# A gated linear recurrence layer followed by a multi-head retention layer

A Trainium2 kernel in Tile, and a series of changes to it. Each change is traced through the code, then its result is given.

The kernel runs two residual layers over 2048 tokens of width 1024: a gated linear recurrence in four channel groups and four token blocks, then retention over four heads and eight token blocks. Most float32 matmul operands are split into a high and a low part, and for most such pairs TensorE forms three products in PSUM. ScalarE applies the table functions and makes the high parts, VectorE makes the low parts and runs the scan, and GpSimd does some elementwise products and stores. Intermediate results y0, x1, h1T and y1, and the split inputs xs, pass through DRAM tiles. Semaphores come from tracked tile accesses, tags have fixed slot counts, and the loads on the sync queue and many ScalarE and VectorE instructions are pinned in program order.

## The inputs

The reference program's inputs, by name, type and shape:

~~~text
x: float32 [1, 2048, 1024]
norm_pre: float32 [2, 1024]
norm_post: float32 [2, 1024]
lru_w_in: float32 [1, 1024, 3072]
lru_conv_w: float32 [1, 4, 1536]
lru_conv_b: float32 [1, 1536]
lru_w_a: float32 [1, 16, 96, 96]
lru_b_a: float32 [1, 1536]
lru_w_x: float32 [1, 16, 96, 96]
lru_b_x: float32 [1, 1536]
lru_lambda: float32 [1, 1536]
lru_w_out: float32 [1, 1536, 1024]
ret_w_in: float32 [1, 1024, 6144]
ret_w_out: float32 [1, 2048, 1024]
~~~

## The kernel

This version passes the check below.

~~~python
import math
from contextlib import ExitStack
import concourse.bass as bass
import concourse.tile as tile
from concourse import mybir
from concourse.masks import make_identity
F32 = mybir.dt.float32
F32R = mybir.dt.float32r
I32 = mybir.dt.int32
AF = mybir.ActivationFunctionType
ALU = mybir.AluOpType
PSUM = bass.MemoryType.PSUM
P = 128
T = 2048
D = 1024
KC = D // P
DR = 1536
NCH = DR // P
NG = 4
TB = 512
NB = T // TB
CW = 4
NH = 4
VH = 512
C = 128
BR = 256
NBR = T // BR
CPB = BR // C
RMS_EPS = 1e-6
GN_EPS = 1e-5
LG = [math.log(1.0 - 2.0 ** (-5.0 - h)) for h in range(NH)]
PASSES = ((0, 0), (0, 1), (1, 0))
class Pool:
    def __init__(self, k, name, tags, side="left"):
        self.ctx = k.tc.tile_pool(name=name, bufs=1, side=side, reuse_waits="tile")
        self.pool = self.ctx.__enter__()
        self.k = k
        self.bufs = {t: b for t, _, _, b in tags}
        self.ready = {t: self.pool.tile(list(sh), dt, tag=t, name=k.uid(t), bufs=b) for t, sh, dt, b in tags}
    def close(self):
        self.ctx.__exit__(None, None, None)
    def tile(self, tag, shape, dt=F32):
        n = 1
        for d in shape[1:]:
            n *= d
        t = self.ready.pop(tag, None)
        if t is None or t.dtype != dt:
            t = self.pool.tile([P, n], dt, tag=tag, name=self.k.uid(tag), bufs=self.bufs[tag])
        v = t[: shape[0], :n]
        if len(shape) > 2:
            names = "abcd"[: len(shape) - 1]
            v = v.rearrange("p (%s) -> p %s" % (" ".join(names), " ".join(names)),
                            **{c: d for c, d in zip(names[1:], shape[2:])})
        return v
class Ordered:
    def __init__(self, engine, tc):
        self.engine, self.tc = engine, tc
    def __getattr__(self, name):
        f = getattr(self.engine, name)
        def call(*a, **kw):
            ins = f(*a, **kw)
            self.tc.keep_in_program_order(ins)
            return ins
        return call
class Kernel:
    def __init__(self, nc, tc, ctx, weights):
        self.nc, self.tc, self.ctx = nc, tc, ctx
        self.va, self.aa = Ordered(nc.vector, tc), Ordered(nc.scalar, tc)
        self.n = 0
        self.lastpe = None
        self.ps = ctx.enter_context(tc.tile_pool(name="ps", bufs=8, space=PSUM))
        self.const = ctx.enter_context(tc.tile_pool(name="const", bufs=1))
        self.wpool = Pool(self, "wpool", (("pad", (P, 24), F32, 1), ("wraw", (P, 1024), F32, 2), ("w", (P, 1024), F32R, 16)))
        self.weights, self.wraw = list(weights), []
        self.ident = self.const.tile([P, P], F32, tag="ident", name="ident")
        make_identity(nc, self.ident)
        self.ones = self.const.tile([P, P], F32, tag="ones", name="ones")
        nc.vector.memset(self.ones, 1.0)
    def uid(self, s):
        self.n += 1
        return f"{s}_{self.n}"
    def pe(self, ins):
        if self.lastpe is not None:
            self.tc.add_manual_dep(ins.ins, self.lastpe.name,
                                   mybir.DependencyInfo(mybir.DependencyClass.NoSync, mybir.DependencyReason.DATA),
                                   reason="order")
        self.lastpe = ins.ins
    def mm(self, out, lhsT, rhs, start, stop):
        self.pe(self.nc.tensor.matmul(out, lhsT, rhs, start=start, stop=stop))
    def transpose(self, out, src):
        self.pe(self.nc.tensor.transpose(out, src, self.ident))
    def load(self, dst, src):
        self.tc.keep_in_program_order(self.nc.sync.dma_start(dst, src))
    def tiny(self, s, n=1, bufs=4):
        return self.const.tile([P, n], F32, tag=f"{s}{n}", name=self.uid(s), bufs=bufs)
    def bank(self, shape, s="ps"):
        n = 1
        for d in shape[1:]:
            n *= d
        t = self.ps.tile([P, 512], F32, tag="ps", name=self.uid(s))
        v = t[: shape[0], :n]
        if len(shape) == 3:
            v = v.rearrange("p (a b) -> p a b", b=shape[2])
        return v
    def kept(self, ins, keep=True):
        if keep:
            self.tc.keep_in_program_order(ins)
    def split(self, hi, lo, raw, keep=False):
        self.kept(self.nc.scalar.activation(hi, raw, AF.Copy), keep)
        self.kept(self.nc.vector.tensor_tensor(lo, raw, hi.bitcast(F32), ALU.subtract), keep)
    def fetch(self, n, pool=None, tag="wraw"):
        while len(self.wraw) < n and self.weights:
            raw = (pool or self.wpool).tile(tag, (P, 1024))
            self.load(raw, self.weights.pop(0))
            self.wraw.append(raw)
    def weight(self, pool=None, tag="w", shape=(P, 1024), keep=True, ahead=2, tiles=None):
        self.fetch(1)
        pool = pool or self.wpool
        hi, lo = tiles or [pool.tile(tag, (P, 1024), F32R) for _ in range(2)]
        self.split(hi, lo, self.wraw.pop(0), keep)
        self.fetch(ahead)
        if len(shape) == 3:
            hi, lo = [t.rearrange("p (k c) -> p k c", c=shape[2]) for t in (hi, lo)]
        return hi, lo
    def rsqrt(self, out, z, n=1, v=None):
        v = v or self.nc.vector
        y, t, zh = self.tiny("rsy", n), self.tiny("rst", n), self.tiny("rsz", n)
        v.tensor_scalar(y.bitcast(I32), z.bitcast(I32), -0.5, 1597463007.0, ALU.mult, ALU.add)
        v.tensor_scalar(zh, z, -0.5, None, ALU.mult)
        for k in range(3):
            if n == 1:
                v.scalar_tensor_tensor(t, y, y, zh, ALU.mult, ALU.mult)
            else:
                v.tensor_tensor(t, y, y, ALU.mult)
                v.tensor_tensor(t, t, zh, ALU.mult)
            v.scalar_tensor_tensor(out if k == 2 else y, t, 1.5, y, ALU.add, ALU.mult)
    def decay_coeffs(self, lam, scratch):
        nc = self.nc
        buf = scratch.tile("c", (P, TB))
        tl = {}
        def t(s, dt=F32):
            tl[s] = buf[:, len(tl) * 16 : len(tl) * 16 + NCH]
            return tl[s] if dt == F32 else tl[s].bitcast(dt)
        ts, tt, stt = nc.vector.tensor_scalar, nc.vector.tensor_tensor, nc.vector.scalar_tensor_tensor
        z, n, r, p = t("z"), t("n"), t("r"), t("p")
        magic = 12582912.0
        stt(z, lam, -1.0, lam, ALU.mult, ALU.max)
        ts(z, z, 87.0, None, ALU.min)
        ts(n, z, 1.4426950408889634, magic, ALU.mult, ALU.add)
        ts(n, n, magic, None, ALU.subtract)
        ln2hi = 0.693359375
        ln2lo = math.log(2.0) - ln2hi
        stt(r, n, ln2hi, z, ALU.mult, ALU.subtract)
        stt(r, n, ln2lo, r, ALU.mult, ALU.add)
        ts(p, r, 1.0 / 40320.0, None, ALU.mult)
        for c in (5040.0, 720.0, 120.0, 24.0, 6.0, 2.0, 1.0):
            stt(p, p, 1.0 / c, r, ALU.add, ALU.mult)
        ts(p, p, 1.0, None, ALU.add)
        w = t("w", I32)
        ts(w, n, -8388608.0, 127.0 * 8388608.0, ALU.mult, ALU.add)
        e = t("e")
        tt(e, p, w.bitcast(F32), ALU.mult)
        d = t("d")
        ts(d, e, 2.0, None, ALU.add)
        nc.vector.reciprocal(d, d)
        s, q = t("s"), t("q")
        tt(s, e, d, ALU.mult)
        tt(q, s, s, ALU.mult)
        u = t("u")
        ts(u, q, 1.0 / 19.0, None, ALU.mult)
        for c in (17.0, 15.0, 13.0, 11.0, 9.0, 7.0, 5.0, 3.0):
            stt(u, u, 1.0 / c, q, ALU.add, ALU.mult)
        stt(u, u, 1.0, s, ALU.add, ALU.mult)
        m = t("m")
        ts(m, lam, -1.0, 0.0, ALU.mult, ALU.max)
        stt(u, u, 2.0, m, ALU.mult, ALU.add)
        kt = self.const.tile([P, NCH], F32, tag="kt", name="kt")
        ke = self.const.tile([P, NCH], F32, tag="ke", name="ke")
        ts(kt, u, 4.0, None, ALU.mult)
        ts(ke, u, -8.0, None, ALU.mult)
        return kt, ke
    def small(self, src, s, queue=None):
        t = self.const.tile(list(src.shape), F32, tag=s, name="c_" + s)
        queue.dma_start(t, src) if queue else self.load(t, src)
        return t
    def rglru(self, x, xT, gain, conv_w, conv_b, gate_w, b_a, b_x, lam, y0):
        nc, aa = self.nc, self.aa
        pool = self.p1 = Pool(self, "p1", (("c", (P, TB), F32, 18), ("ri", (P, 2 * TB), F32, 4),
                                           ("c2", (P, 2 * TB), F32R, 4),
                                           ("gw", (96, 768), F32R, 2), ("dg", (P, P), F32, 2), ("sc", (P, TB), F32, NB),
                                           ("u", (P, TB + CW - 1), F32, 3)))
        px = self.px = Pool(self, "p1x", (("xp", (P, 4 * TB), F32R, 4), ("xr", (P, 1024), F32, 2), ("pad", (P, 24), F32, 1)), "right")
        self.halo, self.last = [None] * 3, [None] * 3
        steps = [(g, b) for g in range(NG) for b in range(NB)]
        self.xsrc = [xT[b, j] for b in range(NB) for j in range(4)]
        self.xraw, self.xnext = [], [(g, b, j) for g, b in steps for j in range(4)]
        self.xs = [[self.tc.dram_tile([P, 4 * TB], F32, name=f"xs_{b}_{j}") for j in range(4)] for b in range(NB)]
        self.gain = self.small(gain, "gain0")
        cw, cb, lam, ba, bx = (self.small(a, t, nc.gpsimd) for a, t in
                               ((conv_w, "cw"), (conv_b, "cb"), (lam, "lam"), (b_a, "ba"), (b_x, "bx")))
        def gates(g):
            raw = pool.tile("ri", (96, 8, 96))
            self.load(raw, gate_w[g])
            gw = [pool.tile("gw", (96, 8, 96), F32R) for _ in range(2)]
            self.split(gw[0], gw[1], raw, True)
            return gw
        w, xp, spill = [], [], []
        for i in range(6):
            spare = (pool, "ri") if i in (2, 3) else ()
            self.fetch(1, *spare)
            if i < 4:
                self.fetch_x(1, *spare)
            w.append(self.weight(shape=(P, KC, P), keep=True, ahead=0))
            if i < 4:
                xp.append(self.x_piece(0, spill))
        stats = [self.row_stats(x, 0, [(pool, "c2")] * 4)]
        gw = gates(0)
        self.fetch_x(2)
        for dst, src in spill:
            self.load(dst, src)
        rows1 = [(self.wpool, "wraw")] * 4
        kt, ke = self.decay_coeffs(lam, pool)
        sc = [pool.tile("sc", (P, TB)) for _ in range(NB)]
        early, tail = [], None
        for n, (g, b) in enumerate(steps):
            final = n + 1 == len(steps)
            def rows(i):
                aa.activation(sc[i], self.row_scale(*stats[i]), AF.Copy)
            mm = self.rglru_gemm(w[:3], xp, n == 0, (lambda: rows(1)) if n == 1 else None)
            if n == 0:
                mg = self.rglru_gemm(w[3:], xp, False, lambda: rows(0))
            us = self.rglru_u(b, mm, sc[b])
            if tail:
                tail.products()
            if n > 0:
                mg = self.rglru_gemm(w[3:], xp, False, (lambda: (rows(2), rows(3))) if n == 1 else None)
            nxt = Tail(self, g, b, gw, ba, bx, kt, ke, y0)
            if final:
                break
            new = []
            if b == 1:
                self.fetch(2)
            if n == 0:
                new += [self.x_piece(2) for _ in range(2)]
                stats.append(self.row_stats(x, 1, rows1))
                nxt.conv(0, us[0], cw, cb)
                new.append(self.x_piece(2))
                nxt.conv(1, us[1], cw, cb)
                new.append(self.x_piece(2))
                nxt.conv(2, us[2], cw, cb)
                nxt.gate(mg, sc[b])
                nxt.pieces()
                nxt.silu()
                both = self.row_stats(x, 2, [(pool, "ri")] * 4 + [(self.wpool, "wraw")] * 4)
                stats += [both, (both[0], 4)]
            else:
                for j in range(3):
                    nxt.conv(j, us[j], cw, cb)
                nxt.pieces()
                if b == 1:
                    early = [self.weight() for _ in range(2)]
                if b == 3:
                    early += [self.weight() for _ in range(2)]
                tail.tanh()
                tail.exp()
                if b == 3:
                    early.append(self.weight())
                tail.decay()
                new.append(self.x_piece(2))
                tail.sqrt()
                for j in range(3):
                    tail.scan(j)
                    new.append(self.x_piece(2))
                if b == 3:
                    early.append(self.weight())
                nxt.gate(mg, sc[b])
                nxt.silu()
            tail, xp = nxt, new
            if b == 3:
                w = [[t.rearrange("p (k c) -> p k c", c=P) for t in e] for e in early]
            if b == 0 and n > 0:
                gw = tail.gw = gates(g)
        px.close()
        self.py = Pool(self, "p2y", (("yp", (P, 1024), F32R, 8), ("yr", (P, 1024), F32, 2), ("pad", (P, 24), F32, 1)), "right")
        self.yraw = []
        self.ysrc = [(y0[b], 4 * m, o) for b in range(NB) for o in (0, 256) for m in range(3)]
        self.fetch_y(2)
        for j in range(3):
            nxt.conv(j, us[j], cw, cb)
        nxt.pieces()
        early += [self.weight() for _ in range(2)]
        tail.tanh()
        tail.exp()
        self.pcs = [[self.y_piece(True)]]
        early += [self.weight()]
        tail.decay()
        tail.sqrt()
        self.pcs[0].append(self.y_piece(True))
        for j in range(3):
            tail.scan(j)
        nxt.products()
        early += [self.weight() for _ in range(3)]
        nxt.gate(mg, sc[b])
        self.pcs[0].append(self.y_piece(True))
        return early, nxt
    def fetch_x(self, n, pool=None, tag="xr"):
        while len(self.xraw) < n and self.xsrc:
            raw = (pool or self.px).tile(tag, (P, 2, TB))
            self.load(raw, self.xsrc.pop(0))
            self.xraw.append(raw)
    def x_piece(self, ahead, later=None):
        g, b, j = self.xnext.pop(0)
        both = self.px.tile("xp", (P, 4 * TB), F32R)
        hi, lo = [both[:, 2 * TB * i : 2 * TB * i + 2 * TB].rearrange("p (c t) -> p c t", t=TB) for i in range(2)]
        if g > 0:
            self.load(both.bitcast(F32), self.xs[b][j])
            return hi, lo
        self.fetch_x(1)
        raw = self.xraw.pop(0)
        for c in range(2):
            k = 2 * j + c
            gk = self.gain[:, k : k + 1]
            self.aa.activation(hi[:, c], raw[:, c], AF.Copy, scale=gk)
        for c in range(2):
            k = 2 * j + c
            gk = self.gain[:, k : k + 1]
            self.va.scalar_tensor_tensor(lo[:, c], raw[:, c], gk, hi[:, c].bitcast(F32), ALU.mult, ALU.subtract)
        if later is None:
            self.nc.gpsimd.dma_start(self.xs[b][j], both.bitcast(F32))
        else:
            later.append((self.xs[b][j], both.bitcast(F32)))
        self.fetch_x(ahead)
        return hi, lo
    def row_stats(self, x, b, homes):
        n = len(homes)
        sq, z, rs = self.tiny("sq", n), self.tiny("z", n), self.tiny("rs", n)
        for i, (pool, tag) in enumerate(homes):
            xn = pool.tile(tag, (P, D))
            self.load(xn, x[b * TB + i * P : b * TB + (i + 1) * P, :])
            self.aa.activation(xn, xn, AF.Square, accum_out=sq[:, i : i + 1])
        self.va.tensor_scalar(z, sq, 1.0 / D, RMS_EPS, ALU.mult, ALU.add)
        self.rsqrt(rs, z, n, self.va)
        return rs, 0
    def row_scale(self, rs, at):
        rbc = self.bank([P, TB], "rbc")
        for i in range(TB // P):
            dg = self.p1.tile("dg", (P, P))
            self.va.tensor_scalar(dg, self.ident, rs[:, at + i : at + i + 1], None, ALU.mult)
            self.mm(rbc[:, i * P : (i + 1) * P], self.ones, dg, start=True, stop=True)
        return rbc
    def rglru_gemm(self, tiles, xp, arrival=False, between=None):
        out = [self.bank([P, TB], "mm") for _ in tiles]
        order = [(k, i) for k in range(KC) for i in range(3)]
        if arrival:
            order.sort(key=lambda e: max(e[0] // 2, e[1]))
        for m, (k, i) in enumerate(order):
            if m == 19 and between:
                between()
            for n, (a, c) in enumerate(PASSES):
                self.mm(out[i], tiles[i][a][:, k, :], xp[k // 2][c][:, k % 2, :],
                        start=(k == 0 and n == 0), stop=(k == KC - 1 and n == 2))
        return out
    def rglru_u(self, b, mm, scale):
        v = self.va
        us = []
        for j in range(3):
            u = self.p1.tile("u", (P, TB + CW - 1))
            v.tensor_tensor(u[:, CW - 1 :], mm[j], scale, ALU.mult)
            if b == 0:
                v.memset(u[:, : CW - 1], 0.0)
            else:
                v.tensor_copy(u[:, : CW - 1], self.halo[j])
            if b < NB - 1:
                self.halo[j] = self.tiny("halo", CW - 1, 6)
                v.tensor_copy(self.halo[j], u[:, TB:])
            us.append(u)
        return us
    def product(self, o, w, piece, ks, K, halves=False):
        order = [(k, i) for i in range(2) for k in ks] if halves else [(k, i) for k in ks for i in range(2)]
        for k, i in order:
            for n, (a, c) in enumerate(PASSES):
                self.mm(o[i], piece(k, c), w[k][a][:, 512 * i : 512 * i + 512],
                        start=(k == 0 and n == 0), stop=(k == K - 1 and n == 2))
    def post_norm(self, res, o, gpost, xres, dst, keep=False):
        nc = self.nc
        sq = self.tiny("psq", 2, 2)
        for i in range(2):
            self.kept(nc.scalar.activation(res[:, 512 * i : 512 * i + 512], o[i], AF.Square, accum_out=sq[:, i : i + 1]), keep)
        z, rs = self.tiny("pz"), self.tiny("prs")
        self.kept(nc.vector.tensor_tensor(z, sq[:, 0:1], sq[:, 1:2], ALU.add), keep)
        nc.vector.tensor_scalar(z, z, 1.0 / D, RMS_EPS, ALU.mult, ALU.add)
        self.rsqrt(rs, z)
        for i in range(2):
            sl = slice(512 * i, 512 * i + 512)
            nc.vector.scalar_tensor_tensor(res[:, sl], o[i], rs, gpost[:, sl], ALU.mult, ALU.mult)
            nc.vector.tensor_tensor(res[:, sl], res[:, sl], xres[:, sl], ALU.add)
        nc.gpsimd.dma_start(dst, res)
    def last_norm(self, res, junk, o, gpost, xres, dst):
        nc = self.nc
        sq = self.tiny("psq", 2, 2)
        halves = [slice(0, 512), slice(512, 1024)]
        for i, sl in enumerate(halves):
            nc.scalar.activation(junk[:, sl], o[i], AF.Square, accum_out=sq[:, i : i + 1])
            nc.vector.tensor_tensor(res[:, sl], o[i], gpost[:, sl], ALU.mult)
        z, rs = self.tiny("pz"), self.tiny("prs")
        nc.vector.tensor_tensor(z, sq[:, 0:1], sq[:, 1:2], ALU.add)
        nc.vector.tensor_scalar(z, z, 1.0 / D, RMS_EPS, ALU.mult, ALU.add)
        self.rsqrt(rs, z)
        for sl, queue in zip(halves, (nc.sync, nc.scalar)):
            nc.vector.scalar_tensor_tensor(res[:, sl], res[:, sl], rs, xres[:, sl], ALU.mult, ALU.add)
            queue.dma_start(dst[:, sl], res[:, sl])
    def rows(self, t, src):
        self.load(t, src.partition_broadcast(P))
        return t
    def fetch_y(self, n):
        while len(self.yraw) < n and self.ysrc:
            src, c, t = self.ysrc.pop(0)
            raw = self.py.tile("yr", (P, 4, 256))
            self.load(raw, src[c : c + 4, :, t : t + 256].rearrange("k p t -> p k t"))
            self.yraw.append(raw)
    def y_piece(self, keep=False):
        self.fetch_y(2)
        hi, lo = [self.py.tile("yp", (P, 4, 256), F32R) for _ in range(2)]
        self.split(hi, lo, self.yraw.pop(0), keep)
        self.fetch_y(2)
        return hi, lo
    def out0(self, w, tail, y0, gpost, gpre, x, x1, h1T, begin):
        nc = self.nc
        pending, o, done = [], {}, {}
        def piece(t):
            pcs, s = self.pcs[t // 2], t % 2
            return lambda k, c: pcs[k // 4][c][:, k % 4, s * P : s * P + P]
        def upto(t, k):
            if t not in o:
                o[t] = [self.bank([P, 512], "o") for _ in range(2)]
            self.product(o[t], w, piece(t), range(done.get(t, 0), k), NCH)
            done[t] = k
        tail.tanh()
        tail.exp()
        tail.decay()
        tail.sqrt()
        tail.silu()
        self.pcs.append([self.y_piece(True)])
        for j in range(3):
            tail.scan(j)
        upto(0, 8)
        upto(1, 8)
        upto(2, 4)
        upto(3, 4)
        self.p1.close()
        m = self.common = Pool(self, "common", tuple((f"m{i}", (P, 1024), F32, n) for i, n in enumerate((2, 2, 2, 2, 1, 3))))
        pw = Pool(self, "p2w", (("pad", (P, 1024), F32, 1), ("w2", (P, 1024), F32R, 8)))
        gpost, gpre = self.rows(m.tile("m4", (P, D)), gpost), self.rows(m.tile("m5", (P, D)), gpre)
        w2 = [pw.tile("w2", (P, 1024), F32R) for _ in range(8)]
        w += [self.weight(keep=False, tiles=w2[i : i + 2]) for i in (0, 2, 4, 6)]
        for q in range(NBR):
            for s in range(2):
                t, t0 = 2 * q + s, q * 256 + s * P
                xr = m.tile("m0", (P, D))
                self.load(xr, x[t0 : t0 + P, :])
                upto(t, NCH)
                if q + 1 == NBR and s == 1:
                    pw.close()
                    self.py.close()
                    then = self.retention_start(h1T, *begin)
                for _ in range((0, 0, 1, 1, 2)[t] if t < 5 else 1):
                    self.to_channels(*pending.pop(0), keep=t + 1 == 2 * NBR)
                if t == 13:
                    self.fetch(4, m, "m5")
                if s == 1:
                    if q == 0:
                        self.pcs[1] += [self.y_piece() for _ in range(2)]
                    elif q + 1 < NBR:
                        self.pcs.append([self.y_piece() for _ in range(3)])
                if t + 1 == 2 * NBR:
                    then[1].w += [self.first_weight(i) for i in range(4, 6)]
                res = m.tile("m1", (P, D))
                self.post_norm(res, o.pop(t), gpost, xr, x1[q][s], t + 1 == 2 * NBR)
                h = m.tile("m2", (P, D))
                sq, z, rs = self.tiny("nsq"), self.tiny("nz"), self.tiny("nrs")
                nc.scalar.activation(h, res, AF.Square, accum_out=sq)
                nc.vector.tensor_scalar(z, sq, 1.0 / D, RMS_EPS, ALU.mult, ALU.add)
                self.rsqrt(rs, z)
                nc.vector.scalar_tensor_tensor(h, res, rs, gpre, ALU.mult, ALU.mult)
                pending.append((h, h1T[q][:, :, s * P : s * P + P]))
        return then, pending[0]
    def to_channels(self, h, dst, keep=False):
        ht = self.common.tile("m3", (P, KC, P))
        for i in range(2):
            tp = self.bank([P, 4, P], "tp")
            for k in range(4):
                kk = 4 * i + k
                self.transpose(tp[:, k, :], h[:, kk * P : kk * P + P])
            self.kept(self.nc.scalar.activation(ht[:, 4 * i : 4 * i + 4, :], tp, AF.Copy), keep)
        self.nc.gpsimd.dma_start(dst, ht)
    def head_weight(self, i, ahead=2):
        args = () if i < 8 else (self.p3, "w3")
        return self.weight(*args, shape=(P, 2, 512) if i >= 4 else (P, KC, P), ahead=ahead)
    def first_weight(self, i):
        w = self.head_weight(i, 2 if i > 7 else 0)
        if i < 6:
            self.fetch(4, *((self.common, "m5") if i in (2, 3) else ()))
        return w
    def retention_start(self, h1T, cos, sin, mask, dec):
        self.p3 = Pool(self, "p3", (("hp", (P, 2 * BR), F32R, 8), ("w3", (P, 1024), F32R, 8)))
        self.p3r = Pool(self, "p3r", (("rotB", (P, 2 * BR), F32, 1), ("rotA", (P, 2 * BR), F32, 2),
                                      ("qp", (P, 1024), F32R, 2), ("kp", (P, 2 * BR), F32R, 4), ("mask", (P, C), F32, 1),
                                      ("cos", (P, BR), F32, 2), ("sin", (P, BR), F32, 2), ("hr", (P, 1024), F32, 2), ("pad", (P, 24), F32, 1)), "right")
        def block(h, q, w):
            return Block(self, h, q, w, h1T, cos, sin, mask)
        blk = block(0, 0, [])
        blk.load()
        blk.w += [self.first_weight(i) for i in range(3)]
        blk.split(True)
        blk.w.append(self.first_weight(3))
        self.dec = self.small(dec, "dec")
        return block, blk
    def retention(self, then, pending, y1):
        block, blk = then
        work, w = iter(()), blk.w
        w += [self.first_weight(i) for i in range(6, 12)]
        for h in range(NH):
            for q in range(NBR):
                end, final = q == NBR - 1, h == NH - 1
                nxt, nblk = [], None
                last = end and final
                for n, _ in enumerate(blk.project()):
                    for _ in range((1, 2, 1, 1, 1, 1, 1, 2, 0, 0)[n] if last else 1):
                        next(work, None)
                    if pending and n == 6:
                        self.to_channels(*pending)
                        pending = None
                    if end and not final and n >= 2:
                        nxt.append(self.head_weight(n - 2))
                    if q == 0 and h > 0 and 2 <= n < 6:
                        w.append(self.head_weight(6 + n))
                    if n == 4 and not last:
                        nblk = block(h + end, 0 if end else q + 1, nxt if end else w)
                        nblk.load()
                    if last:
                        if n == 2:
                            raw = [self.p3r.tile("hr", (P, 8, P)) for _ in range(2)]
                            self.out1_load(y1, 0, raw)
                        if n == 4:
                            ybuf = [self.wpool.tile("w", (P, 8, P), F32R) for _ in range(4)]
                            self.split(ybuf[0], ybuf[1], raw[0])
                        if n == 5:
                            self.split(ybuf[2], ybuf[3], raw[1])
                        nxt += [self.weight() for _ in range((0, 0, 0, 0, 0, 0, 2, 1, 2, 1)[n])]
                        if n == 7:
                            work = blk.attend(y1)
                        if n >= 7:
                            for _ in range((1, 3, 1)[n - 7]):
                                next(work)
                if nblk:
                    nblk.split()
                    for _ in work:
                        pass
                    work = blk.attend(y1)
                    blk = nblk
                if end:
                    w = nxt
        self.work, self.ybuf = work, ybuf
        return w
    def out1_load(self, y1, t, raw):
        q, s = divmod(t, 2)
        for m in range(2):
            self.load(raw[m], y1[q][:, s, 8 * m : 8 * m + 8, :])
    def out1(self, w, y1, gpost, x1, out):
        self.p3.close()
        m, n = self.common, T // P
        left = Pool(self, "p4", (("yr", (P, 1024), F32, 2), ("w4", (P, 1024), F32R, 10)))
        o = [self.bank([P, 512], "o") for _ in range(2)]
        def weights(c0, c1, pool=left, tag="w4"):
            for c in range(c0, c1):
                w.append(self.weight(pool, tag, ahead=0))
                self.fetch(4, *((left, "yr") if c in (8, 9) else ()))
        def piece(buf):
            return lambda k, c: buf[2 * (k // 8) + c][:, k % 8, :]
        def first(c0, c1):
            self.product(o, w, piece(self.ybuf), range(c0, c1), 16)
        self.fetch(4, left, "yr")
        weights(6, 8)
        first(0, 3)
        next(self.work)
        next(self.work)
        weights(8, 10)
        first(3, 8)
        for _ in self.work:
            pass
        self.p3r.close()
        right = Pool(self, "p4r", (("yp", (P, 1024), F32R, 4), ("w5", (P, 1024), F32R, 4), ("pad", (P, 24), F32, 1)), "right")
        weights(10, 11)
        weights(11, 12, m, "m3")
        weights(12, 13, m, "m5")
        first(8, 11)
        weights(13, 14, m, "m2")
        weights(14, 16, right, "w5")
        gpost = self.rows(m.tile("m4", (P, D)), gpost)
        first(11, 16)
        ybuf = [self.ybuf, [right.tile("yp", (P, 8, P), F32R) for _ in range(4)]]
        for t in range(n):
            if t > 0:
                o = [self.bank([P, 512], "o") for _ in range(2)]
                self.product(o, w, piece(ybuf[t % 2]), range(16), 16, t == n - 1)
            if t + 1 < n:
                raw = [left.tile("yr", (P, 8, P)) if t else m.tile("m0", (P, 8, P)) for _ in range(2)]
                self.out1_load(y1, t + 1, raw)
                buf = ybuf[(t + 1) % 2]
                for i in range(2):
                    self.split(buf[2 * i], buf[2 * i + 1], raw[i])
            xr = m.tile("m0", (P, D))
            self.load(xr, x1[t // 2][t % 2])
            dst = out[t * P : t * P + P, :]
            if t + 1 < n:
                self.post_norm(m.tile("m1", (P, D)), o, gpost, xr, dst)
            else:
                self.last_norm(m.tile("m1", (P, D)), m.tile("m1", (P, D)), o, gpost, xr, dst)
        right.close()
        left.close()
        m.close()
class Tail:
    def __init__(self, k, g, b, gw, ba, bx, kt, ke, y0):
        self.k, self.nc, self.pool, self.g, self.b, self.gw = k, k.nc, k.p1, g, b, gw
        self.ba, self.bx, self.kt, self.ke, self.y0 = ba, bx, kt, ke, y0
        self.xc, self.xcp = [], []
        self.xd = self.pool.tile("c2", (96, 2, TB), F32R)
    def conv(self, j, u, cw, cb):
        k, ch = self.k, 3 * self.g + j
        v = self.pool.tile("c", (P, TB))
        k.va.tensor_scalar(v, u[:, :TB], cw[:, ch, 0:1], cb[:, ch : ch + 1], ALU.mult, ALU.add)
        for t in range(1, CW):
            k.va.scalar_tensor_tensor(v, u[:, t : t + TB], cw[:, ch, t : t + 1], v, ALU.mult, ALU.add)
        self.xc.append(v)
    def pieces(self):
        k = self.k
        for j in range(3):
            vp = self.pool.tile("c2", (P, 2, TB), F32R)
            k.split(vp[:, 0], vp[:, 1], self.xc[j], True)
            self.nc.gpsimd.dma_start(self.xd[32 * j : 32 * j + 32].bitcast(F32), vp[96:128].bitcast(F32))
            self.xcp.append(vp)
    def products(self):
        nc, pool, k = self.nc, self.pool, self.k
        ri = self.ri = [pool.tile("ri", (P, 2, TB)) for _ in range(3)]
        rd = pool.tile("ri", (96, 2, TB))
        banks = [k.bank([96, TB], "gt") for _ in range(4)]
        for i, j in enumerate((3, 0, 1, 2)):
            src = self.xd if j == 3 else self.xcp[j][:96]
            dst = rd if j == 3 else ri[j][:96]
            for e, bias in ((0, self.ba), (1, self.bx)):
                o = banks[(2 * i + e) % 4]
                for n, (a, c) in enumerate(PASSES):
                    k.mm(o, self.gw[a][:, 4 * e + j, :], src[:, c, :], start=(n == 0), stop=(n == 2))
                k.aa.activation(dst[:, e, :], o, AF.Sigmoid, bias=bias[:, 4 * self.g + j : 4 * self.g + j + 1])
            if j == 3:
                for m in range(3):
                    k.aa.dma_start(ri[m][96:128], rd[32 * m : 32 * m + 32])
    def gate(self, mg, scale):
        self.sg = [self.pool.tile("c", (P, TB)) for _ in range(3)]
        for j in range(3):
            self.k.va.tensor_tensor(self.sg[j], mg[j], scale, ALU.mult)
    def silu(self):
        for j in range(3):
            self.k.aa.activation(self.sg[j], self.sg[j], AF.Silu)
    def tanh(self):
        self.tt = [self.pool.tile("c", (P, TB)) for _ in range(3)]
        for j in range(3):
            ch = 3 * self.g + j
            self.k.aa.activation(self.tt[j], self.ri[j][:, 0, :], AF.Tanh, scale=self.kt[:, ch : ch + 1])
    def exp(self):
        self.ee = [self.pool.tile("c", (P, TB)) for _ in range(3)]
        for j in range(3):
            ch = 3 * self.g + j
            self.k.aa.activation(self.ee[j], self.ri[j][:, 0, :], AF.Exp, scale=self.ke[:, ch : ch + 1])
    def decay(self):
        for j in range(3):
            h, e = self.tt[j], self.ee[j]
            i = self.ri[j][:, 1, :]
            self.nc.gpsimd.tensor_tensor(i, i, self.xc[j], ALU.mult)
            self.k.va.scalar_tensor_tensor(e, e, 1.0, h, ALU.add, ALU.mult)
            self.k.va.tensor_scalar(e, e, -1.0, 1.0, ALU.mult, ALU.add)
    def sqrt(self):
        for j in range(3):
            self.k.aa.activation(self.ri[j][:, 0, :], self.tt[j], AF.Sqrt)
    def scan(self, j):
        nc, k, b = self.nc, self.k, self.b
        s, i, h, e, sg = self.ri[j][:, 0, :], self.ri[j][:, 1, :], self.tt[j], self.ee[j], self.sg[j]
        k.va.scalar_tensor_tensor(s, e, 1.0, s, ALU.add, ALU.mult)
        k.va.tensor_tensor(s, s, i, ALU.mult)
        k.va.tensor_tensor_scan(h, e, s, 0.0 if b == 0 else k.last[j], ALU.mult, ALU.add)
        if b < NB - 1:
            k.last[j] = k.tiny("last", 1, 6)
            k.va.tensor_copy(k.last[j], h[:, TB - 1 : TB])
        nc.gpsimd.tensor_tensor(sg, h, sg, ALU.mult)
        nc.gpsimd.dma_start(self.y0[b][3 * self.g + j], sg)
class Block:
    state = statep = None
    def __init__(self, k, h, q, w, h1T, cos, sin, mask):
        self.k, self.nc, self.h, self.q, self.w = k, k.nc, h, q, w
        self.h1T, self.cos, self.sin, self.mask = h1T, cos, sin, mask
    def first(self, c):
        return self.q == 0 and c == 0
    def last(self, c):
        return self.q == NBR - 1 and c == CPB - 1
    def load(self):
        k, pr = self.k, self.k.p3r
        self.raw = []
        for m in range(2):
            raw = pr.tile("hr", (P, 4, BR))
            k.load(raw, self.h1T[self.q][:, 4 * m : 4 * m + 4, :])
            self.raw.append(raw)
        self.cs, self.sn = pr.tile("cos", (P, BR)), pr.tile("sin", (P, BR))
        k.load(self.cs, self.cos[self.q])
        k.load(self.sn, self.sin[self.q])
    def split(self, keep=False):
        self.hp = []
        for i in range(4):
            hi, lo = [self.k.p3.tile("hp", (P, 2, BR), F32R) for _ in range(2)]
            self.k.split(hi, lo, self.raw[i // 2][:, 2 * (i % 2) : 2 * (i % 2) + 2], keep)
            self.hp.append((hi, lo))
    def chan_major(self, t, bank, i):
        for k in range(KC):
            for n, (a, c) in enumerate(PASSES):
                self.k.mm(bank[:, i, :], self.w[t][a][:, k, :], self.hp[k // 2][c][:, k % 2, :],
                          start=(i == 0 and k == 0 and n == 0), stop=(i == 1 and k == KC - 1 and n == 2))
    def token_major(self, t, bank, c, ks):
        for k in ks:
            for n, (a, e) in enumerate(PASSES):
                self.k.mm(bank, self.hp[k // 2][a][:, k % 2, c * C : c * C + C], self.w[t + k // 2][e][:, k % 2, :],
                          start=(k == 0 and n == 0), stop=(k == KC - 1 and n == 2))
    def rotary(self, bank):
        nc = self.nc
        A, B = self.k.p3r.tile("rotA", (P, 2, BR)), self.k.p3r.tile("rotB", (P, 2, BR))
        cb = self.cs.unsqueeze(1).broadcast_to([P, 2, BR])
        sb = self.sn.unsqueeze(1).broadcast_to([P, 2, BR])
        nc.vector.tensor_tensor(A, bank, cb, ALU.mult)
        nc.vector.tensor_tensor(B, bank, sb, ALU.mult)
        nc.vector.tensor_tensor(A[:, 0], A[:, 0], B[:, 1], ALU.subtract)
        nc.vector.tensor_tensor(A[:, 1], A[:, 1], B[:, 0], ALU.add)
        return A
    def project(self):
        nc, k, p3, m = self.nc, self.k, self.k.p3r, self.k.common
        if self.q == 0:
            k.mk = p3.tile("mask", (P, C))
            k.load(k.mk, self.mask[self.h])
        self.mk = k.mk
        bq = k.bank([P, 2, BR], "q")
        self.chan_major(0, bq, 0)
        yield
        self.chan_major(1, bq, 1)
        Q = self.rotary(bq)
        self.qp = p3.tile("qp", (P, 2, CPB, 2, C), F32R)
        Qv = Q.rearrange("p d (c t) -> p d c t", t=C)
        for d in range(2):
            k.split(self.qp[:, d, :, 0, :], self.qp[:, d, :, 1, :], Qv[:, d])
        yield
        bk = k.bank([P, 2, BR], "k")
        self.chan_major(2, bk, 0)
        yield
        self.chan_major(3, bk, 1)
        self.K = self.rotary(bk)
        self.kp = [p3.tile("kp", (P, 2, BR), F32R) for _ in range(2)]
        k.split(self.kp[0], self.kp[1], self.K)
        yield
        self.vps = []
        for c in range(CPB):
            bv = k.bank([P, VH], "v")
            self.token_major(4, bv, c, range(KC))
            vp = m.tile("m0", (P, 2, VH), F32R)
            k.split(vp[:, 0], vp[:, 1], bv)
            self.vps.append(vp)
            yield
        self.sg = m.tile("m1", (P, CPB, VH))
        for c in range(CPB):
            bg = k.bank([P, VH], "g")
            self.token_major(8, bg, c, range(4))
            yield
            self.token_major(8, bg, c, range(4, KC))
            nc.scalar.activation(self.sg[:, c], bg, AF.Silu)
            yield
    def scores(self, c):
        nc, k = self.nc, self.k
        tok = slice(c * C, c * C + C)
        bs = k.bank([P, 2, C], "s")
        for n, (d, a) in enumerate(((0, 0), (0, 1), (1, 0), (1, 1))):
            k.mm(bs, self.kp[a][:, d, tok], self.qp[:, d, c, :, :], start=(n == 0), stop=(n == 3))
        if not self.last(c):
            bt = k.bank([P, 2, C], "kt")
            for d in range(2):
                k.transpose(bt[:, d, :], self.K[:, d, tok])
        f = k.common.tile("m2", (P, 6, C))
        r = k.common.tile("m3", (P, 6, C), F32R)
        S2, self.gn = f[:, 4:6], f[:, 0:4]
        self.sp, self.kd = r[:, 4:6], r[:, 0:4].rearrange("p (a d) c -> p a d c", d=2)
        nc.vector.tensor_tensor(S2, bs, self.mk.unsqueeze(1).broadcast_to([P, 2, C]), ALU.mult)
        S = S2[:, 0]
        nc.vector.tensor_tensor(S, S2[:, 0], S2[:, 1], ALU.add)
        k.split(self.sp[:, 0], self.sp[:, 1], S)
        if not self.last(c):
            kdec = k.dec[:, self.h : self.h + 1]
            nc.scalar.activation(self.kd[:, 0], bt, AF.Copy, scale=kdec)
            nc.vector.scalar_tensor_tensor(self.kd[:, 1], bt, kdec, self.kd[:, 0].bitcast(F32), ALU.mult, ALU.subtract)
    def output(self, c):
        nc, k, vp = self.nc, self.k, self.vps[c]
        bo = k.bank([P, VH], "o")
        mms = []
        if not self.first(c):
            for d in range(2):
                for a, e in PASSES:
                    mms.append((self.qp[:, d, c, a, :], Block.statep[d][:, e, :]))
        for a, e in PASSES:
            mms.append((self.sp[:, a, :], vp[:, e, :]))
        for n, (l, r) in enumerate(mms):
            k.mm(bo, l, r, start=(n == 0), stop=(n == len(mms) - 1))
        if not self.last(c):
            if self.first(c):
                Block.state = k.common.tile("m4", (P, 2, VH))
            newp = [k.common.tile("m5", (P, 2, VH), F32R) for d in range(2)]
            for d in range(2):
                st = Block.state[:, d]
                bst = k.bank([P, VH], "st")
                for n, (a, e) in enumerate(PASSES):
                    k.mm(bst, self.kd[:, a, d, :], vp[:, e, :], start=(n == 0), stop=(n == 2))
                if self.first(c):
                    nc.vector.tensor_copy(st, bst)
                else:
                    nc.vector.scalar_tensor_tensor(st, st, math.exp(C * LG[self.h]), bst, ALU.mult, ALU.add)
                k.split(newp[d][:, 0], newp[d][:, 1], st)
            Block.statep = newp
        dec, h = k.dec, self.h
        st, mv, z, rs, nb = (k.tiny(s, n, 2) for s, n in (("bst", 6), ("mv", 2), ("gz", 1), ("grs", 1), ("nb", 1)))
        nc.vector.bn_stats(st, bo)
        nc.vector.bn_aggr(mv, st)
        nc.vector.tensor_scalar(z, mv[:, 1:2], dec[:, 8 + h : 9 + h], GN_EPS, ALU.mult, ALU.add)
        k.rsqrt(rs, z)
        nc.vector.tensor_scalar(rs, rs, dec[:, 4 + h : 5 + h], None, ALU.mult)
        nc.vector.scalar_tensor_tensor(nb, mv[:, 0:1], -1.0, rs, ALU.mult, ALU.mult)
        gn = self.gn
        nc.scalar.activation(gn, bo.rearrange("p (e c) -> p e c", c=C), AF.Identity, bias=nb, scale=rs)
        nc.vector.tensor_tensor(gn, gn, self.y_of(c), ALU.mult)
        return gn
    def gated(self, c, gn):
        k = self.k
        by = k.bank([P, 4, C], "y")
        for e in range(4):
            k.transpose(by[:, e, :], gn[:, e, :])
        self.nc.scalar.activation(self.y_of(c), by, AF.Copy)
    def y_of(self, c):
        return self.sg[:, c].rearrange("p (e t) -> p e t", t=C)
    def attend(self, y1):
        self.scores(0)
        yield
        yield
        g0 = self.output(0)
        yield
        self.scores(1)
        yield
        yield
        self.gated(0, g0)
        yield
        g1 = self.output(1)
        yield
        yield
        yield
        self.gated(1, g1)
        self.nc.gpsimd.dma_start(y1[self.q][:, :, 4 * self.h : 4 * self.h + 4, :],
                                 self.sg.rearrange("p c (e t) -> p c e t", t=C))
def build(nc, tc, a):
    with ExitStack() as ctx:
        weights = [a["w_in0"][g, i] for g in range(NG) for i in range(6)] + [a["w_out0"][k] for k in range(NCH)]
        weights += [a["w_in1"][h, i] for h in range(NH) for i in range(12)] + [a["w_out1"][k] for k in range(16)]
        k = Kernel(nc, tc, ctx, weights)
        y0 = [tc.dram_tile([NCH, P, TB], F32, name=f"y0_{b}") for b in range(NB)]
        x1 = [tc.dram_tile([2, P, D], F32, name=f"x1_{q}") for q in range(NBR)]
        h1T = [tc.dram_tile([P, KC, BR], F32, name=f"h1T_{q}") for q in range(NBR)]
        y1 = [tc.dram_tile([P, CPB, 16, C], F32, name=f"y1_{q}") for q in range(NBR)]
        w, tail = k.rglru(a["x"], a["xT"], a["gain0"], a["conv_w"], a["conv_b"], a["gate_w"],
                    a["b_a"], a["b_x"], a["lam"], y0)
        then, pending = k.out0(w, tail, y0, a["gpost0"], a["gpre1"], a["x"], x1, h1T,
                               (a["cos"], a["sin"], a["mask"], a["dec"]))
        w = k.retention(then, pending, y1)
        k.out1(w, y1, a["gpost1"], x1, a["out"])
        k.wpool.close()
def layout(np, x, norm_pre, norm_post, lru_w_in, lru_conv_w, lru_conv_b, lru_w_a, lru_b_a,
           lru_w_x, lru_b_x, lru_lambda, lru_w_out, ret_w_in, ret_w_out):
    f = np.float32
    perm = np.concatenate([
        np.concatenate([np.arange(96) + 96 * (4 * g + j), np.arange(32) + 96 * (4 * g + 3) + 32 * j])
        for g in range(NG) for j in range(3)])
    a = {}
    a["x"] = x[0]
    a["xT"] = x[0].reshape(NB, TB, 4, 2, P).transpose(0, 2, 4, 3, 1)
    wi = lru_w_in[0].reshape(D, 2, DR)[:, :, perm]
    a["w_in0"] = wi.reshape(KC, P, 2, NG, 3, P).transpose(3, 2, 4, 1, 0, 5).reshape(NG, 6, P, 1024)
    a["gain0"] = norm_pre[0].reshape(KC, P).T
    a["conv_w"] = lru_conv_w[0][:, perm].reshape(CW, NCH, P).transpose(2, 1, 0)
    a["conv_b"] = lru_conv_b[0][perm].reshape(NCH, P).T
    gw = np.stack([lru_w_a[0].reshape(NG, 4, 96, 96), lru_w_x[0].reshape(NG, 4, 96, 96)], 1)
    a["gate_w"] = gw.transpose(0, 3, 1, 2, 4).reshape(NG, 96, 8, 96)
    a["b_a"] = lru_b_a[0].reshape(16, 96).T
    a["b_x"] = lru_b_x[0].reshape(16, 96).T
    a["lam"] = lru_lambda[0][perm].reshape(NCH, P).T
    a["w_out0"] = lru_w_out[0][perm].reshape(NCH, P, D)
    a["gpost0"] = norm_post[0]
    a["gpre1"] = norm_pre[1]
    a["gpost1"] = norm_post[1]
    w1 = ret_w_in[0].reshape(KC, P, 6 * D)
    heads = []
    for h in range(NH):
        tiles = []
        for base, n in ((256 * h, 2), (1024 + 256 * h, 2)):
            for i in range(n):
                tiles.append(w1[:, :, base + i * P : base + i * P + P].transpose(1, 0, 2).reshape(P, 1024))
        for base in (2048 + 512 * h, 4096 + 512 * h):
            for i in range(4):
                tiles.append(w1[2 * i : 2 * i + 2, :, base : base + 512].transpose(1, 0, 2).reshape(P, 1024))
        heads.append(np.stack(tiles))
    a["w_in1"] = np.stack(heads)
    a["w_out1"] = ret_w_out[0].reshape(16, P, D)
    inv = (f(10000.0) ** (-np.arange(0, 256, 2, dtype=f) / f(256))).astype(f)
    ang = (np.arange(T, dtype=f)[:, None] * inv[None, :]).astype(f).astype(np.float64)
    a["cos"] = np.cos(ang).astype(f).T.reshape(P, NBR, BR).transpose(1, 0, 2)
    a["sin"] = np.sin(ang).astype(f).T.reshape(P, NBR, BR).transpose(1, 0, 2)
    lg = np.array(LG)
    i = np.arange(C, dtype=np.float64)
    m = np.where(i[None, :] >= i[:, None], 1.0, 0.0)[None] * np.exp(-(i[None, :, None] + 1.0) * lg[:, None, None])
    a["mask"] = m.astype(f)
    kd = np.exp((C - 1.0 - i[:, None]) * lg[None, :])
    qd = np.exp((i[:, None] + 1.0) * lg[None, :]) / 16.0
    a["dec"] = np.concatenate([kd, qd, qd * qd], 1).astype(f)
    return {n: np.ascontiguousarray(v, dtype=f) for n, v in a.items()}
def kernel(**inputs):
    import numpy as np
    import concourse.bacc as bacc
    from concourse.bass_utils import run_bass_kernel_spmd
    arrays = layout(np, **{n: np.asarray(v) for n, v in inputs.items()})
    nc = bacc.Bacc("TRN2", target_bir_lowering=False, num_devices=1)
    aps = {n: nc.dram_tensor(n, v.shape, F32, kind="ExternalInput").ap() for n, v in arrays.items()}
    aps["out"] = nc.dram_tensor("out", (T, D), F32, kind="ExternalOutput").ap()
    with tile.TileContext(nc, schedule_with_timeline_sim=True) as tc:
        build(nc, tc, aps)
    r = run_bass_kernel_spmd(nc, [arrays], core_ids=[0])
    return r.results[0]["out"].reshape(1, T, D)
~~~

## The check

Each version is built for the chip and then run in the instruction-level simulator with its race detector on. The run must end, and the outputs must be finite and agree with the reference within bounds. A version can fail by a data race (a PSUM bank conflict among them), a semaphore race, a deadlock, NaN or inf, wrong values, a read of memory that it has not written, or a refusal by the build. The simulator fills memory that was never written with NaN and refuses most reads of bytes that still belong to an earlier tile. Tile gives a tile its slot at its first write; tiles of one tag take their slots in the order in which the code first writes them, while other ready work may be reordered; a deadlock over slots is found when the kernel is built.

## Change 1, to the kernel above

~~~diff
--- before.py
+++ after.py
@@ -654,7 +654,7 @@
                 k.aa.activation(dst[:, e, :], o, AF.Sigmoid, bias=bias[:, 4 * self.g + j : 4 * self.g + j + 1])
             if j == 3:
                 for m in range(3):
-                    k.aa.dma_start(ri[m][96:128], rd[32 * m : 32 * m + 32])
+                    nc.sync.dma_start(ri[m][96:128], rd[32 * m : 32 * m + 32])
     def gate(self, mg, scale):
         self.sg = [self.pool.tile("c", (P, TB)) for _ in range(3)]
         for j in range(3):
~~~

In Tail.products, the three copies from rd into rows 96 to 127 of ri move from the program-ordered scalar queue to nc.sync, with no program-order pin. Two things are to be checked: whether every reader of ri[m][96:128] waits for its copy on the sync queue, and whether the unpinned copies and the pinned loads on that queue can all proceed without a cycle over the ri slots.

Rows 96 to 127 of each `ri[m]` are written by `nc.sync.dma_start(ri[m][96:128], rd[32 * m : 32 * m + 32])`. The readers are `tanh` and `exp` on `self.ri[j][:, 0, :]` and `decay` on `self.ri[j][:, 1, :]`, over all 128 rows and later in the code. These dependencies are derived from tile accesses, not from the issuing queue, so each reader waits on its copy's semaphore and each copy waits for the two `j == 3` Sigmoids. The Trainium skill's page "DMA: Bandwidth & Descriptors" states that the full increment means the data has landed. Every reader is covered.

Tag `ri` has 4 slots and `products` takes 4 tiles: `rd`, first written by a Sigmoid, then three `ri` tiles, first written by the copies. The previous tail's scans, its `rd` copies and the split of any gate `raw` all stand earlier in the code.

So a copy waits only on earlier code. Having no pin, it is not held behind any pinned load. A later `gates` load may wait for `rd` to be released, but none of the copies out of that `rd` waits for that load, and no circle forms.

Verdict: it passes the check.

Result: the version passed the check.

## Change 2, on top of change 1

~~~diff
--- before.py
+++ after.py
@@ -242,6 +242,8 @@
                 self.fetch(2)
             if n == 0:
                 new += [self.x_piece(2) for _ in range(2)]
+                for dst, src in spill:
+                    self.load(dst, src)
                 stats.append(self.row_stats(x, 1, rows1))
                 nxt.conv(0, us[0], cw, cb)
                 new.append(self.x_piece(2))
~~~

A second pass of the spill stores into xs is added in the first step, after two x_piece(2) calls, and the earlier pass stays. Two things are to be checked: whether those x_piece(2) calls can obtain xp slots without waiting on spill stores that follow them on the sync queue, and whether each xs[0][j] finally holds its block 0 piece when later groups load it.

Tag `xp` has 4 slots, all filled before the step loop by block 0's pieces. Tag `xr` has 2, filled by `self.fetch_x(2)` with the first two pieces of block 1. The added `self.load(dst, src)` is now the last reader of each old `xp` tile. The first `x_piece(2)` writes a fifth `xp` tile with an activation that reads the older `xr` tile, then its `self.fetch_x(ahead)` loads a third `xr` tile. `load` pins every transfer it issues on sync in program order, so that load precedes the added stores.

The circle closes. The third `xr` load needs one of 2 held slots, and the older one is freed only after `x_piece` has read it. That activation needs one of 4 held `xp` slots. The oldest is freed only after its added store, and the store stands behind the third `xr` load on sync.

At the other place, both passes send the same tiles to the same `xs[0][j]`, so the contents would be right. The schedule cannot be completed.

Verdict: it deadlocks.

Result: the version deadlocked.

~~~text
DeadlockException: Deadlock detected!
Tile xr_69_474 (needed by I-475, InstDMACopy from kernel.py::93) is waiting for a slot of tag 'xr' of pool 'p1x' (bufs=2); all of that tag's slots are held by xr_47_242, xr_48_244.
Tile xp_68_468 (needed by I-469, InstActivation from kernel.py::61) is waiting for a slot of tag 'xp' of pool 'p1x' (bufs=4); all of that tag's slots are held by xp_11_117, xp_19_165, xp_23_177, xp_28_190.
If the tiles on a line above must be live at the same time, raise bufs= for their tag or give some of them another tag.
  line 942, in kernel: with tile.TileContext(nc, schedule_with_timeline_sim=True) as tc:
~~~

## Change 3, on top of change 1

~~~diff
--- before.py
+++ after.py
@@ -92,7 +92,7 @@
     def load(self, dst, src):
         self.tc.keep_in_program_order(self.nc.sync.dma_start(dst, src))
     def tiny(self, s, n=1, bufs=4):
-        return self.const.tile([P, n], F32, tag=f"{s}{n}", name=self.uid(s), bufs=bufs)
+        return self.const.tile([P, n], F32, tag=f"{s}{n}", name=self.uid(s), bufs=bufs if n < 12 else 1)
     def bank(self, shape, s="ps"):
         n = 1
         for d in shape[1:]:
@@ -187,7 +187,7 @@
         nc, aa = self.nc, self.aa
         pool = self.p1 = Pool(self, "p1", (("c", (P, TB), F32, 18), ("ri", (P, 2 * TB), F32, 4),
                                            ("c2", (P, 2 * TB), F32R, 4),
-                                           ("gw", (96, 768), F32R, 2), ("dg", (P, P), F32, 2), ("sc", (P, TB), F32, NB),
+                                           ("gw", (96, 768), F32R, 2), ("dg", (P, P), F32, 4), ("sc", (P, TB), F32, NB),
                                            ("u", (P, TB + CW - 1), F32, 3)))
         px = self.px = Pool(self, "p1x", (("xp", (P, 4 * TB), F32R, 4), ("xr", (P, 1024), F32, 2), ("pad", (P, 24), F32, 1)), "right")
         self.halo, self.last = [None] * 3, [None] * 3
@@ -216,9 +216,7 @@
         stats = [self.row_stats(x, 0, [(pool, "c2")] * 4)]
         gw = gates(0)
         self.fetch_x(2)
-        for dst, src in spill:
-            self.load(dst, src)
-        rows1 = [(self.wpool, "wraw")] * 4
+        rows1 = self.row_tiles(x, 1, [(self.wpool, "wraw")] * 4)
         kt, ke = self.decay_coeffs(lam, pool)
         sc = [pool.tile("sc", (P, TB)) for _ in range(NB)]
         early, tail = [], None
@@ -242,6 +240,8 @@
                 self.fetch(2)
             if n == 0:
                 new += [self.x_piece(2) for _ in range(2)]
+                for dst, src in spill:
+                    self.load(dst, src)
                 stats.append(self.row_stats(x, 1, rows1))
                 nxt.conv(0, us[0], cw, cb)
                 new.append(self.x_piece(2))
@@ -331,12 +331,17 @@
             later.append((self.xs[b][j], both.bitcast(F32)))
         self.fetch_x(ahead)
         return hi, lo
-    def row_stats(self, x, b, homes):
-        n = len(homes)
-        sq, z, rs = self.tiny("sq", n), self.tiny("z", n), self.tiny("rs", n)
+    def row_tiles(self, x, b, homes):
+        tiles = []
         for i, (pool, tag) in enumerate(homes):
             xn = pool.tile(tag, (P, D))
             self.load(xn, x[b * TB + i * P : b * TB + (i + 1) * P, :])
+            tiles.append(xn)
+            yield xn
+    def row_stats(self, x, b, homes):
+        n = len(homes) if isinstance(homes, list) else TB // P
+        sq, z, rs = self.tiny("sq", n), self.tiny("z", n), self.tiny("rs", n)
+        for i, xn in enumerate(self.row_tiles(x, b, homes) if isinstance(homes, list) else homes):
             self.aa.activation(xn, xn, AF.Square, accum_out=sq[:, i : i + 1])
         self.va.tensor_scalar(z, sq, 1.0 / D, RMS_EPS, ALU.mult, ALU.add)
         self.rsqrt(rs, z, n, self.va)
~~~

The spill stores move behind two x_piece(2) calls, rows1 becomes a row_tiles generator, dg gets four buffers, and wide tiny tiles get one. Two things are to be checked: whether the generator issues each wraw load before its Square and in a workable queue order, and whether the spill stores can read the old xp tiles without blocking the x_piece(2) calls ahead of them.

`rows1` is now a generator, so calling `row_tiles` issues nothing. Its body runs when `row_stats` iterates it in step 0: each `next` takes a `wraw` tile, issues `self.load(xn, ...)` and yields, and the Square follows. With `n` equal to 4, that interleaving is the one of the version it starts from, so this place holds. The widest `tiny` has 8 columns, so `bufs if n < 12 else 1` changes nothing, and `dg` only gains depth.

The 4 `xp` slots hold block 0's pieces, and each is still to be read by its spill store. The 2 `xr` slots hold the pieces loaded by `self.fetch_x(2)`. The first `x_piece(2)` activation reads the older `xr` tile and writes a fifth `xp` tile. Its `self.fetch_x(ahead)` then loads a third `xr` tile, pinned on sync ahead of the moved stores.

That load waits for an `xr` slot, which waits for the activation. The activation waits for an `xp` slot, which waits for a spill store. The store waits behind the load. The circle is closed and nothing in it can move.

Verdict: it deadlocks.

Result: the version deadlocked.

~~~text
DeadlockException: Deadlock detected!
Tile xr_69_470 (needed by I-471, InstDMACopy from kernel.py::93) is waiting for a slot of tag 'xr' of pool 'p1x' (bufs=2); all of that tag's slots are held by xr_47_242, xr_48_244.
Tile xp_68_464 (needed by I-465, InstActivation from kernel.py::61) is waiting for a slot of tag 'xp' of pool 'p1x' (bufs=4); all of that tag's slots are held by xp_11_117, xp_19_165, xp_23_177, xp_28_190.
If the tiles on a line above must be live at the same time, raise bufs= for their tag or give some of them another tag.
  line 945, in kernel: with tile.TileContext(nc, schedule_with_timeline_sim=True) as tc:
~~~

## Change 4, to the kernel above

~~~diff
--- before.py
+++ after.py
@@ -447,6 +447,15 @@
         upto(1, 8)
         upto(2, 4)
         upto(3, 4)
+        tail.decay()
+        tail.sqrt()
+        tail.silu()
+        tail.scan(0)
+        self.pcs[1].append(self.y_piece(True))
+        upto(2, 8)
+        upto(3, 8)
+        tail.scan(1)
+        tail.scan(2)
         self.p1.close()
         m = self.common = Pool(self, "common", tuple((f"m{i}", (P, 1024), F32, n) for i, n in enumerate((2, 2, 2, 2, 1, 3))))
         pw = Pool(self, "p2w", (("pad", (P, 1024), F32, 1), ("w2", (P, 1024), F32R, 8)))
@@ -469,7 +478,7 @@
                     self.fetch(4, m, "m5")
                 if s == 1:
                     if q == 0:
-                        self.pcs[1] += [self.y_piece() for _ in range(2)]
+                        self.pcs[1].append(self.y_piece())
                     elif q + 1 < NBR:
                         self.pcs.append([self.y_piece() for _ in range(3)])
                 if t + 1 == 2 * NBR:
@@ -654,7 +663,7 @@
                 k.aa.activation(dst[:, e, :], o, AF.Sigmoid, bias=bias[:, 4 * self.g + j : 4 * self.g + j + 1])
             if j == 3:
                 for m in range(3):
-                    k.aa.dma_start(ri[m][96:128], rd[32 * m : 32 * m + 32])
+                    k.load(ri[m][96:128], rd[32 * m : 32 * m + 32])
     def gate(self, mg, scale):
         self.sg = [self.pool.tile("c", (P, TB)) for _ in range(3)]
         for j in range(3):
~~~

In out0, calls of decay, sqrt, silu, scan, y_piece and upto are added before p1.close(), one later y_piece is dropped, and products copies rd through k.load. Two things are to be checked: whether pcs[1]'s second y_piece gets yp slots whose readers all precede it, and whether ri, tt, ee and sg hold the inputs that the added Tail calls need for correct y0.

Tag `yp` has 8 slots. `pcs[0]` holds three pieces of two tiles, and the first piece of `pcs[1]` fills the last two slots. The added `y_piece(True)` therefore takes the slots of `pcs[0][0]`, which only chunks 0 to 3 of token tiles 0 and 1 read. `upto(0, 8)` and `upto(1, 8)` precede it, and `w` holds eight weights, those that `upto(2, 8)` needs among them. This place holds.

Before the added lines, `tail` has already run `tanh`, `exp`, `decay`, `sqrt`, `silu` and all three scans. At the first `sqrt`, `self.tt[j]` is a tanh of a non-negative product. `scan` then overwrites that tile: `k.va.tensor_tensor_scan(h, e, s, ...)` has `h = self.tt[j]`, so `tt` now holds the recurrence state, which can be negative because the convolution output `xc` can be.

The added `decay` does not write `tt`. The added `sqrt` hands this signed state to `AF.Sqrt`, whose domain excludes negative values. The added scans would also store a twice-gated `sg` into `y0`, but each reads the `ri` row that this `sqrt` writes, so the Sqrt is met first.

Verdict: the build refuses it.

Result: the version was refused by the build.

~~~text
AssertionError: Valid range for Sqrt on the Scalar Engine is [0.0, 3.32306998946229e35], got -0.35806286
~~~

## Change 5, on top of change 1

~~~diff
--- before.py
+++ after.py
@@ -216,9 +216,7 @@
         stats = [self.row_stats(x, 0, [(pool, "c2")] * 4)]
         gw = gates(0)
         self.fetch_x(2)
-        for dst, src in spill:
-            self.load(dst, src)
-        rows1 = [(self.wpool, "wraw")] * 4
+        rows1 = self.row_tiles(x, 1, [(self.wpool, "wraw")] * 4)
         kt, ke = self.decay_coeffs(lam, pool)
         sc = [pool.tile("sc", (P, TB)) for _ in range(NB)]
         early, tail = [], None
@@ -331,12 +329,17 @@
             later.append((self.xs[b][j], both.bitcast(F32)))
         self.fetch_x(ahead)
         return hi, lo
-    def row_stats(self, x, b, homes):
-        n = len(homes)
-        sq, z, rs = self.tiny("sq", n), self.tiny("z", n), self.tiny("rs", n)
+    def row_tiles(self, x, b, homes):
+        tiles = []
         for i, (pool, tag) in enumerate(homes):
             xn = pool.tile(tag, (P, D))
             self.load(xn, x[b * TB + i * P : b * TB + (i + 1) * P, :])
+            tiles.append(xn)
+            yield xn
+    def row_stats(self, x, b, homes):
+        n = len(homes) if isinstance(homes, list) else TB // P
+        sq, z, rs = self.tiny("sq", n), self.tiny("z", n), self.tiny("rs", n)
+        for i, xn in enumerate(self.row_tiles(x, b, homes) if isinstance(homes, list) else homes):
             self.aa.activation(xn, xn, AF.Square, accum_out=sq[:, i : i + 1])
         self.va.tensor_scalar(z, sq, 1.0 / D, RMS_EPS, ALU.mult, ALU.add)
         self.rsqrt(rs, z, n, self.va)
~~~

The loop that issues the spill stores after fetch_x(2) is removed, and row loading moves into a row_tiles generator that rows1 hands to row_stats. Two things are to be checked: whether xs[0][j] is written before x_piece loads it for later groups, and whether the generator loads each wraw tile before its Square and at a workable point in the sync queue's order.

For block 0 of group 0, `x_piece(0, spill)` takes the branch `later.append((self.xs[b][j], both.bitcast(F32)))`, which records a pair and issues no store. The only loop that turned those four pairs into transfers is deleted, and `spill` is not used again. The `self.nc.gpsimd.dma_start(self.xs[b][j], ...)` branch runs only when `later` is None, which is the case for blocks 1 to 3.

Each step prepares the pieces of the next one, so step 3 prepares group 1, block 0. There `g > 0` holds, and `self.load(both.bitcast(F32), self.xs[b][j])` reads `xs[0][0]`. None of its 128 × 2048 elements has been written, so the whole tile is NaN. On a chip the block 0 products of groups 1 to 3 would take whatever bytes that DRAM holds as input.

The generator itself is in order. Its body runs only as `row_stats` iterates it, giving load, then Square, for each of four `wraw` tiles at the same point of the sync queue as in the version it starts from. The unwritten `xs[0][j]` decides.

Verdict: it produces NaN or inf.

Result: the version produced NaN or inf.

~~~text
NonfiniteError: xs_0_0_120 has 262144 nan elements, 100%
~~~
